# Reduction of the squared activations before the RMS-norm sum: pairwise folding on VectorE, the ones-matmul on TensorE, and their event

A Trainium2 kernel in raw Bass, reviewed for correctness before it was run.

## The reference

~~~python
import jax, jax.numpy as jnp
from jax import lax
import numpy as np
import math
D_MODEL = 1024
BATCH = 1
SEQ = 256
DEPTH = 2
ATTN_HEADS = 8
ATTN_HEAD_DIM = 64
ATTN_WIDTH = ATTN_HEADS * ATTN_HEAD_DIM
IDX_HEADS = 4
IDX_HEAD_DIM = 64
MAX_TOPK = 256
Q_BLOCK = 128
HGRN_HEADS = 4
HGRN_KEY_DIM = 128
HGRN_VAL_DIM = 128
HGRN_F_WIDTH = HGRN_HEADS * HGRN_KEY_DIM
HGRN_WIDTH = HGRN_HEADS * HGRN_VAL_DIM
HGRN_CHUNK = 64
D_FF = -(-8 * D_MODEL // (3 * 256)) * 256
ROPE_THETA = 10000.0
EPS = 1e-6
IN_WIDTHS = (ATTN_WIDTH, ATTN_WIDTH, ATTN_WIDTH,
             IDX_HEADS * IDX_HEAD_DIM, IDX_HEAD_DIM, IDX_HEADS,
             HGRN_F_WIDTH, HGRN_F_WIDTH, HGRN_WIDTH, HGRN_WIDTH,
             D_MODEL, D_MODEL)
D_IN = sum(IN_WIDTHS)
def rmsnorm(x, g):
    xf = x.astype(jnp.float32)
    xf = xf * lax.rsqrt(jnp.mean(xf * xf, axis=-1, keepdims=True) + EPS)
    return xf.astype(x.dtype) * g
def rope_tables(positions, dim):
    inv = ROPE_THETA ** (-jnp.arange(0, dim, 2, dtype=jnp.float32) / dim)
    ang = positions.astype(jnp.float32)[..., None] * inv
    return jnp.cos(ang)[:, :, None, :], jnp.sin(ang)[:, :, None, :]
def apply_rope(x, cos, sin):
    half = x.shape[-1] // 2
    x1 = x[..., :half].astype(jnp.float32)
    x2 = x[..., half:].astype(jnp.float32)
    return jnp.concatenate([x1 * cos - x2 * sin, x2 * cos + x1 * sin], axis=-1).astype(x.dtype)
def dsa_attention(q, k, v, qi, ki, wi):
    B, T, H, Dh = q.shape
    topk = min(MAX_TOPK, T // 4)
    nb = T // Q_BLOCK
    scale = Dh ** -0.5
    key_pos = jnp.arange(T)
    ki32 = ki.astype(jnp.float32)
    gather = jax.vmap(lambda a, i: a[i])
    def to_blocks(a):
        return a.reshape((B, nb, Q_BLOCK) + a.shape[2:]).swapaxes(0, 1)
    def block_fn(args):
        qb, qib, wib, start = args
        qpos = start + jnp.arange(Q_BLOCK)
        visible = key_pos[None, :] <= qpos[:, None]
        rel = jax.nn.relu(jnp.einsum('bqhd,bsd->bqhs', qib.astype(jnp.float32), ki32))
        score = jnp.einsum('bqh,bqhs->bqs', wib.astype(jnp.float32), rel)
        score = jnp.where(visible[None], score, -jnp.inf)
        _, idx = lax.top_k(score, topk)
        k_sel = gather(k, idx).astype(jnp.float32)
        v_sel = gather(v, idx).astype(jnp.float32)
        logits = jnp.einsum('bqhd,bqkhd->bhqk', qb.astype(jnp.float32), k_sel) * scale
        valid = idx <= qpos[None, :, None]
        logits = jnp.where(valid[:, None], logits, -jnp.inf)
        p = jax.nn.softmax(logits, axis=-1)
        return jnp.einsum('bhqk,bqkhd->bqhd', p, v_sel).astype(q.dtype)
    starts = jnp.arange(nb) * Q_BLOCK
    out = lax.map(block_fn, (to_blocks(q), to_blocks(qi), to_blocks(wi), starts))
    return out.swapaxes(0, 1).reshape(B, T, H * Dh)
def hgrn2_chunked(q, k, v, log_f):
    B, T, H, dk = q.shape
    dv = v.shape[-1]
    C = HGRN_CHUNK
    nc = T // C
    def chunks(a):
        return a.reshape(B, nc, C, H, a.shape[-1]).transpose(1, 0, 3, 2, 4)
    b = jnp.cumsum(chunks(log_f), axis=3)
    causal = jnp.tril(jnp.ones((C, C), dtype=bool))
    def step(S, xs):
        qc, kc, vc, bc = xs
        inter = jnp.einsum('bhtd,bhde->bhte', qc * jnp.exp(bc), S)
        diff = bc[:, :, :, None, :] - bc[:, :, None, :, :]
        decay = jnp.exp(jnp.where(causal[:, :, None], diff, -jnp.inf))
        A = jnp.einsum('bhtd,bhsd,bhtsd->bhts', qc, kc, decay)
        intra = jnp.einsum('bhts,bhse->bhte', A, vc)
        b_last = bc[:, :, -1:, :]
        S = jnp.exp(b_last[:, :, 0, :])[..., None] * S + jnp.einsum(
            'bhsd,bhse->bhde', kc * jnp.exp(b_last - bc), vc)
        return S, inter + intra
    S0 = jnp.zeros((B, H, dk, dv), jnp.float32)
    _, o = lax.scan(step, S0, (chunks(q), chunks(k), chunks(v), b))
    return o.transpose(1, 0, 3, 2, 4).reshape(B, T, H, dv)
def first_inputs(seed: int = 0) -> dict:
    key = jax.random.key(seed)
    ks = jax.random.split(key, 16)
    f32 = jnp.float32
    x = jax.random.normal(ks[0], (BATCH, SEQ, D_MODEL), f32)
    offset = jax.random.randint(ks[1], (BATCH, 1), 0, 4096, dtype=jnp.int32)
    positions = offset + jnp.arange(SEQ, dtype=jnp.int32)[None, :]
    res_scale = (2 * DEPTH) ** -0.5
    w_in = jax.random.normal(ks[2], (DEPTH, D_MODEL, D_IN), f32) * D_MODEL ** -0.5
    w_proj_attn = jax.random.normal(ks[3], (DEPTH, ATTN_WIDTH, D_MODEL), f32) * ATTN_WIDTH ** -0.5
    w_proj_hgrn = jax.random.normal(ks[4], (DEPTH, HGRN_WIDTH, D_MODEL), f32) * HGRN_WIDTH ** -0.5
    w_out = jax.random.normal(ks[5], (DEPTH, D_MODEL, D_MODEL), f32) * D_MODEL ** -0.5 * res_scale
    norm_mix = 1.0 + 0.02 * jax.random.normal(ks[6], (DEPTH, D_MODEL), f32)
    norm_ffn = 1.0 + 0.02 * jax.random.normal(ks[7], (DEPTH, D_MODEL), f32)
    q_norm = 1.0 + 0.02 * jax.random.normal(ks[8], (DEPTH, ATTN_HEAD_DIM), f32)
    k_norm = 1.0 + 0.02 * jax.random.normal(ks[9], (DEPTH, ATTN_HEAD_DIM), f32)
    hgrn_norm = 1.0 + 0.02 * jax.random.normal(ks[10], (DEPTH, HGRN_VAL_DIM), f32)
    hgrn_lower_bound = 0.5 * jax.random.normal(ks[11], (DEPTH, HGRN_F_WIDTH), f32)
    w_ffn_in = jax.random.normal(ks[12], (DEPTH, D_MODEL, 2 * D_FF), f32) * D_MODEL ** -0.5
    w_ffn_out = jax.random.normal(ks[13], (DEPTH, D_FF, D_MODEL), f32) * D_FF ** -0.5 * res_scale
    return {"x": x, "positions": positions, "w_in": w_in, "w_proj_attn": w_proj_attn,
            "w_proj_hgrn": w_proj_hgrn, "w_out": w_out, "norm_mix": norm_mix, "norm_ffn": norm_ffn,
            "q_norm": q_norm, "k_norm": k_norm, "hgrn_norm": hgrn_norm,
            "hgrn_lower_bound": hgrn_lower_bound, "w_ffn_in": w_ffn_in, "w_ffn_out": w_ffn_out}
def first_block(x, positions, w_in, w_proj_attn, w_proj_hgrn, w_out, norm_mix, norm_ffn,
              q_norm, k_norm, hgrn_norm, hgrn_lower_bound, w_ffn_in, w_ffn_out):
    B, T, _ = x.shape
    cos, sin = rope_tables(positions, ATTN_HEAD_DIM)
    split_points = list(np.cumsum(IN_WIDTHS)[:-1])
    lb_all = jnp.cumsum(jax.nn.softmax(hgrn_lower_bound.astype(jnp.float32), axis=0), axis=0)
    lb_all = lb_all - lb_all[:1]
    for l in range(DEPTH):
        h = rmsnorm(x, norm_mix[l])
        proj = h @ w_in[l]
        aq, ak, av, iq, ik, iw, hq, hf, hi, hg, ga, gb = jnp.split(proj, split_points, axis=-1)
        aq = apply_rope(rmsnorm(aq.reshape(B, T, ATTN_HEADS, ATTN_HEAD_DIM), q_norm[l]), cos, sin)
        ak = apply_rope(rmsnorm(ak.reshape(B, T, ATTN_HEADS, ATTN_HEAD_DIM), k_norm[l]), cos, sin)
        av = av.reshape(B, T, ATTN_HEADS, ATTN_HEAD_DIM)
        iq = apply_rope(iq.reshape(B, T, IDX_HEADS, IDX_HEAD_DIM), cos, sin) * (IDX_HEAD_DIM ** -0.5)
        ik = apply_rope(ik[:, :, None, :], cos, sin)[:, :, 0, :]
        iw = iw * (IDX_HEADS ** -0.5)
        y_attn = dsa_attention(aq, ak, av, iq, ik, iw)
        lb = lb_all[l].reshape(HGRN_HEADS, HGRN_KEY_DIM)
        hf32 = hf.astype(jnp.float32).reshape(B, T, HGRN_HEADS, HGRN_KEY_DIM)
        log_f = jnp.logaddexp(jnp.log(lb), jnp.log1p(-lb) + jax.nn.log_sigmoid(hf32))
        k_in = -jnp.expm1(log_f)
        q_h = jax.nn.silu(hq.astype(jnp.float32)).reshape(B, T, HGRN_HEADS, HGRN_KEY_DIM)
        v_h = hi.astype(jnp.float32).reshape(B, T, HGRN_HEADS, HGRN_VAL_DIM)
        o = hgrn2_chunked(q_h, k_in, v_h, log_f).astype(x.dtype)
        o = rmsnorm(o, hgrn_norm[l]) * jax.nn.silu(hg.reshape(B, T, HGRN_HEADS, HGRN_VAL_DIM))
        y_hgrn = o.reshape(B, T, HGRN_WIDTH)
        merged = jax.nn.sigmoid(ga) * (y_attn @ w_proj_attn[l]) + jax.nn.sigmoid(gb) * (y_hgrn @ w_proj_hgrn[l])
        x = x + merged @ w_out[l]
        h = rmsnorm(x, norm_ffn[l])
        g, u = jnp.split(h @ w_ffn_in[l], 2, axis=-1)
        x = x + (jax.nn.silu(g) * u) @ w_ffn_out[l]
    return x
DEPTH_2 = 1
D_MIX = D_MODEL
ATTN_WIDTH_2 = D_MIX // 2
HEAD_DIM = 64
N_HEADS = ATTN_WIDTH_2 // HEAD_DIM
CONV_WIDTH = D_MIX - ATTN_WIDTH_2
CONV_GROUPS = CONV_WIDTH // HEAD_DIM
CONV_K = 31
D_IN_2 = 3 * ATTN_WIDTH_2 + N_HEADS + 2 * CONV_WIDTH
D_FF_2 = int(math.ceil((8 * D_MODEL / 3) / 256) * 256)
N_MOD = 6
def rms_norm(x, g):
    xf = x.astype(jnp.float32)
    y = xf * lax.rsqrt(jnp.mean(xf * xf, axis=-1, keepdims=True) + EPS)
    return (y * g.astype(jnp.float32)).astype(x.dtype)
def layer_norm(x, g, b):
    xf = x.astype(jnp.float32)
    mu = jnp.mean(xf, axis=-1, keepdims=True)
    var = jnp.mean(jnp.square(xf - mu), axis=-1, keepdims=True)
    y = (xf - mu) * lax.rsqrt(var + EPS)
    return (y * g.astype(jnp.float32) + b.astype(jnp.float32)).astype(x.dtype)
def fox_attention(q, k, v, log_f):
    B, S, H, Dh = q.shape
    nb = S // Q_BLOCK
    scale = Dh ** -0.5
    cum = jnp.cumsum(log_f, axis=1)
    cum_k = jnp.transpose(cum, (0, 2, 1))[:, :, None, :]
    q_blocks = jnp.transpose(q.reshape(B, nb, Q_BLOCK, H, Dh), (1, 0, 2, 3, 4))
    c_blocks = jnp.transpose(cum.reshape(B, nb, Q_BLOCK, H), (1, 0, 3, 2))
    k_pos = jnp.arange(S, dtype=jnp.int32)
    def one_block(args):
        i, q_blk, c_blk = args
        s = jnp.einsum('bqhd,bkhd->bhqk', q_blk, k).astype(jnp.float32) * scale
        s = s + c_blk[..., None] - cum_k
        q_pos = i * Q_BLOCK + jnp.arange(Q_BLOCK, dtype=jnp.int32)
        mask = k_pos[None, :] <= q_pos[:, None]
        s = jnp.where(mask[None, None], s, -jnp.inf)
        p = jax.nn.softmax(s, axis=-1)
        return jnp.einsum('bhqk,bkhd->bqhd', p.astype(v.dtype), v)
    outs = lax.map(one_block, (jnp.arange(nb, dtype=jnp.int32), q_blocks, c_blocks))
    return jnp.transpose(outs, (1, 0, 2, 3, 4)).reshape(B, S, H * Dh)
def causal_depthwise_conv(u, w, b):
    C = u.shape[-1]
    out = lax.conv_general_dilated(
        u, w[:, None, :].astype(u.dtype), window_strides=(1,), padding=((CONV_K - 1, 0),),
        dimension_numbers=('NWC', 'WIO', 'NWC'), feature_group_count=C)
    return out + b.astype(u.dtype)
def hybrid_mixer(h, w_in, b_f, conv_w, conv_b, conv_ln_g, conv_ln_b, w_o):
    B, S, _ = h.shape
    proj = h @ w_in
    splits = [ATTN_WIDTH_2, 2 * ATTN_WIDTH_2, 3 * ATTN_WIDTH_2, 3 * ATTN_WIDTH_2 + N_HEADS,
              3 * ATTN_WIDTH_2 + N_HEADS + CONV_WIDTH]
    q, k, v, f_logit, conv_val, conv_gate = jnp.split(proj, splits, axis=-1)
    q = q.reshape(B, S, N_HEADS, HEAD_DIM)
    k = k.reshape(B, S, N_HEADS, HEAD_DIM)
    v = v.reshape(B, S, N_HEADS, HEAD_DIM)
    log_f = jax.nn.log_sigmoid((f_logit + b_f).astype(jnp.float32))
    attn = fox_attention(q, k, v, log_f)
    u = conv_val * jax.nn.sigmoid(conv_gate)
    u = causal_depthwise_conv(u, conv_w, conv_b)
    u = jax.nn.silu(layer_norm(u, conv_ln_g, conv_ln_b))
    return jnp.concatenate([attn, u], axis=-1) @ w_o
def swiglu_ffn(h, w_ffn_in, w_ffn_out):
    g, u = jnp.split(h @ w_ffn_in, 2, axis=-1)
    return (jax.nn.silu(g) * u) @ w_ffn_out
def second_inputs(seed: int = 0) -> dict:
    key = jax.random.key(seed)
    ks = jax.random.split(key, 24)
    f32 = jnp.float32
    L, D = DEPTH_2, D_MODEL
    def nrm(k, shape, s):
        return jax.random.normal(k, shape, f32) * s
    x = jax.random.normal(ks[0], (BATCH, SEQ, D), f32)
    c = jax.random.normal(ks[1], (BATCH, D), f32)
    w_in = jnp.concatenate([
        nrm(ks[2], (L, D, 3 * ATTN_WIDTH_2), D ** -0.5),
        nrm(ks[3], (L, D, N_HEADS), 0.5 * D ** -0.5),
        nrm(ks[4], (L, D, 2 * CONV_WIDTH), D ** -0.5),
    ], axis=-1)
    b_f = 2.5 + 0.5 * jax.random.normal(ks[5], (L, N_HEADS), f32)
    conv_w = nrm(ks[6], (L, CONV_K, CONV_WIDTH), CONV_K ** -0.5)
    conv_b = nrm(ks[7], (L, CONV_WIDTH), 0.01)
    conv_ln_g = 1.0 + nrm(ks[8], (L, CONV_WIDTH), 0.05)
    conv_ln_b = nrm(ks[9], (L, CONV_WIDTH), 0.01)
    w_o = nrm(ks[10], (L, D_MIX, D), D_MIX ** -0.5)
    w_ffn_in = nrm(ks[11], (L, D, 2 * D_FF_2), D ** -0.5)
    w_ffn_out = nrm(ks[12], (L, D_FF_2, D), D_FF_2 ** -0.5)
    mix_pre_g = 1.0 + nrm(ks[13], (L, D), 0.05)
    mix_post_g = 1.0 + nrm(ks[14], (L, D), 0.05)
    ffn_pre_g = 1.0 + nrm(ks[15], (L, D), 0.05)
    ffn_post_g = 1.0 + nrm(ks[16], (L, D), 0.05)
    ada_w = nrm(ks[17], (L, D, N_MOD * D), 0.5 * D ** -0.5)
    ada_b = nrm(ks[18], (L, N_MOD * D), 0.01)
    return {"x": x, "c": c, "w_in": w_in, "b_f": b_f, "conv_w": conv_w, "conv_b": conv_b,
            "conv_ln_g": conv_ln_g, "conv_ln_b": conv_ln_b, "w_o": w_o,
            "w_ffn_in": w_ffn_in, "w_ffn_out": w_ffn_out,
            "mix_pre_g": mix_pre_g, "mix_post_g": mix_post_g,
            "ffn_pre_g": ffn_pre_g, "ffn_post_g": ffn_post_g,
            "ada_w": ada_w, "ada_b": ada_b}
def second_block(x, c, w_in, b_f, conv_w, conv_b, conv_ln_g, conv_ln_b, w_o,
              w_ffn_in, w_ffn_out, mix_pre_g, mix_post_g, ffn_pre_g, ffn_post_g,
              ada_w, ada_b):
    c_act = jax.nn.silu(c)
    for i in range(DEPTH_2):
        mod = c_act @ ada_w[i] + ada_b[i]
        sh1, sc1, g1, sh2, sc2, g2 = [m[:, None, :] for m in jnp.split(mod, N_MOD, axis=-1)]
        h = rms_norm(x, mix_pre_g[i]) * (1.0 + sc1) + sh1
        y = hybrid_mixer(h, w_in[i], b_f[i], conv_w[i], conv_b[i], conv_ln_g[i], conv_ln_b[i], w_o[i])
        x = x + g1 * rms_norm(y, mix_post_g[i])
        h = rms_norm(x, ffn_pre_g[i]) * (1.0 + sc2) + sh2
        y = swiglu_ffn(h, w_ffn_in[i], w_ffn_out[i])
        x = x + g2 * rms_norm(y, ffn_post_g[i])
    return x
def setup_inputs(seed=0):
    out = dict(first_inputs(seed))
    for name, value in second_inputs(seed + 1).items():
        if name != "x":
            out[name + "_2"] = value
    return out
def reference(
    x, positions, w_in, w_proj_attn, w_proj_hgrn, w_out, norm_mix, norm_ffn, q_norm, k_norm,
    hgrn_norm, hgrn_lower_bound, w_ffn_in, w_ffn_out, c_2, w_in_2, b_f_2, conv_w_2, conv_b_2,
    conv_ln_g_2, conv_ln_b_2, w_o_2, w_ffn_in_2, w_ffn_out_2, mix_pre_g_2, mix_post_g_2,
    ffn_pre_g_2, ffn_post_g_2, ada_w_2, ada_b_2,
):
    x = first_block(
        x, positions, w_in, w_proj_attn, w_proj_hgrn, w_out, norm_mix, norm_ffn, q_norm, k_norm,
        hgrn_norm, hgrn_lower_bound, w_ffn_in, w_ffn_out,
    )
    return second_block(
        x, c_2, w_in_2, b_f_2, conv_w_2, conv_b_2, conv_ln_g_2, conv_ln_b_2, w_o_2, w_ffn_in_2,
        w_ffn_out_2, mix_pre_g_2, mix_post_g_2, ffn_pre_g_2, ffn_post_g_2, ada_w_2, ada_b_2,
    )
_drawn_inputs = setup_inputs
def setup_inputs(seed=0):
    import zlib
    import numpy as np
    out = dict(_drawn_inputs(seed))
    spreads = {}
    factors = {'norm_mix': 4.07,
     'norm_ffn': 4.4,
     'q_norm': 8.0,
     'k_norm': 8.0,
     'hgrn_norm': 8.0,
     'hgrn_lower_bound': 6.234,
     'conv_b_2': 64.0,
     'conv_ln_g_2': 37.312,
     'conv_ln_b_2': 200.0,
     'mix_pre_g_2': 13.019,
     'mix_post_g_2': 34.224,
     'ffn_pre_g_2': 27.312,
     'ffn_post_g_2': 36.6,
     'ada_b_2': 4.0}
    for name, (base, spread) in spreads.items():
        noise = np.random.default_rng([zlib.crc32(name.encode()), seed]).standard_normal(out[name].shape)
        drawn = base * np.exp(spread * noise) if base else spread * noise
        out[name] = __import__('jax').numpy.asarray(drawn.astype(out[name].dtype))
    for name, factor in factors.items():
        out[name] = (out[name] * factor).astype(out[name].dtype)
    return out
~~~

## The kernel before

This version passed the check below.

Parts that the change does not touch are left out, as marked.

~~~python
import math
from contextlib import ExitStack
import numpy as np
import concourse.bass as bass
from concourse import mybir
F32 = mybir.dt.float32
F32R = mybir.dt.float32r
I32 = mybir.dt.int32
U8 = mybir.dt.uint8
ALU = mybir.AluOpType
ACT = mybir.ActivationFunctionType
AX = mybir.AxisListType.X
P = 128
D = 1024
T = 256
NT = T // P
KC = D // P
DH = 64
H = 8
IH = 4
TOPK = 64
RH = 4
CH = 64
FF = 2816
FS = FF // 256
CONV_K = 31
SCALE = DH ** -0.5
EPS = 1e-6
NEG = -1e30
TAKEN = -3e38
LEVELS = (1, 2, 4, 8, 16, 32, 64)
LEVEL_BANK = (2, 3, 1, 2, 3, 0, 1, 2)
RAW = 6
SPL = 3
UC = 256
COLS = {}
# ... lines 37 to 40 left out
NPAR = sum(n for _, n in COLS.values())
CCOLS = {"ident": (0, 128), "vis": (128, 256), "inv": (384, 32), "eps": (416, 1)}
NCON = 417
W_AQ, W_AK, W_AV, W_IQ, W_IK, W_HQ, W_HF, W_HI, W_HG, W_GA, W_GB = (
    0, 512, 1024, 1536, 1792, 1860, 2372, 2884, 3396, 3908, 4932)
IKW = DH + IH
V_Q, V_K, V_V, V_F, V_VAL, V_GATE = 0, 512, 1024, 1536, 1544, 2056
PADW = T + CONV_K - 1
# ... lines 49 to 77 left out
UNITS = plan_units()
U0 = {b: min(n for n, u in enumerate(UNITS) if u[1] == b) for b in range(3)}
UOUT = {b: min(n for n, u in enumerate(UNITS) if u[0] in ("out", "tout") and u[1] == b) for b in range(3)}
UFF = {b: min(n for n, u in enumerate(UNITS) if u[:2] == ("gate", b)) for b in range(3)}
ADA_LAYER = 12
ADA_STEP = (1, 2, 3, 3, 4, 5, 5, 6, 6, 7, 8, 8)
ADA_STEPS = sorted(set(ADA_STEP))
ADA_GROUPS = [[j for j in range(ADA_LAYER) if ADA_STEP[j] == i] for i in ADA_STEPS]
ADA_AFTER = {UFF[b] + n: ADA_LAYER * b + j for b in range(2)
# ... lines 87 to 89 left out
LANDED = []
# ... lines 91 to 96 left out
NTH_NORM = {1: 0, 3: 1, 4: 2, 5: 3}
# ... lines 98 to 134 left out
BANKS, MOD_FREE = plan_banks()
def build(nc, a, out):
# ... lines 137 to 144 left out
    hl = at("h_lo", [P, KC, T], F32R, 112)
    hn = at("h_norm", [P, KC, T], F32, 120)
    rel = at("rel", [P, IH, T], F32, 120)
    ytm = at("y_tm", [P, NT, 512], F32, 120)
# ... lines 149 to 184 left out
    AT = at("AT", [P, RH, 3, P], F32, 167)
# ... lines 186 to 231 left out
    gqk = small("qk_gain", [P, 2, 2, DH])
    ones = small("ones", [P, P])
    cosT = small("cos", [P, NT, DH])
    sinT = small("sin", [P, NT, DH])
# ... lines 236 to 260 left out
    S = [nc.alloc_psum_tensor(f"stream{i}", [P, 512], F32)[:] for i in range(4)]
    A = [nc.alloc_psum_tensor(f"steps{i}", [P, 512], F32)[:] for i in range(4)]
    sem = nc.alloc_semaphore
    class Event:
        def __init__(self, name, n=1):
            self.sem, self.n, self.seen = sem(name), n, 0
        def at(self, b, i=0):
            return self.sem, b * self.n + i + 1
        def upto(self, b):
            return self.sem, (b + 1) * self.n
    class Lane:
        def __init__(self, name):
            self.sem, self.count, self.last = sem(name), 0, None
        def step(self):
            self.count += 1
            self.last = (self.sem, self.count)
            return self.sem, 1
        def mark(self, event):
            event.seen += 1
            self.last = (event.sem, event.seen)
            return event.sem, 1
    landed = [sem(f"raw_landed{i}") for i in range(RAW)]
    ada_landed = [sem(f"ada_landed{i}") for i in range(2)]
    split_hi, split_lo, unit_done = sem("split_hi"), sem("split_lo"), sem("unit_done")
    def lo_at(m):
        return split_lo, m + 1
    ada_summed, ada_done = sem("ada_summed"), sem("ada_done")
    evac = {"act": sem("evac_by_act"), "dve": sem("evac_by_dve")}
    x_in = [sem(f"x_in{j}") for j in range(4)]
    gains_in, par_in, masks_in, out_done = sem("gains_in"), sem("params_in"), sem("masks_in"), sem("out_done")
    ones_set, cact_set = Event("ones_set"), Event("cact_set")
    rope_arg, rope_trig, lb_exp, lb_set, lb_max = (Event(n) for n in ("rope_arg", "rope_trig", "lb_exp", "lb_set", "lb_max"))
    n_sq, n_ms, n_rs, n_hn, n_hi, n_lo = (Event(n, k) for n, k in (
        ("norm_squares", 4), ("norm_sum", 1), ("norm_rstd", 1), ("norm_out", 4), ("norm_hi", 4), ("norm_lo", 4)))
    n_fold, p_fold = Event("norm_squares_folded", 4), Event("post_squares_folded", 4)
    p_sq, p_ms, p_rs = Event("post_squares", 4), Event("post_sum"), Event("post_rstd")
    x_hi, x_lo, n_rt, rt_set = Event("x_gained_hi", 4), Event("x_gained_lo", 4), Event("rstd_turned"), Event("rstd_of_token_set")
    sg_silu, d_part = Event("gate_silu_set", 2), Event("down_part", 3)
    x_new = Event("x_updated", 4)
    y_copied = Event("y2_copied", 4)
    x2_new = Event("x2_updated", 4)
    g_diag, g_row, g_set = Event("gain_diagonals_set"), Event("gain_rows", 2), Event("gain_rows_set", 2)
    x_turned, x_set, o_sq2, o_rs2 = Event("x_turned", 4), Event("x_tm_set", 4), Event("out_squares", 4), Event("out_rstd", 2)
    x_scaled, x_sq2, x_ms2 = Event("x_tm_scaled_by_act", 2), Event("x_tm_squares"), Event("x_tm_mean_squares")
    p_part, x_rs, x_norm, h_turned = Event("out_part", 3), Event("x_tm_rstd"), Event("x_tm_normed_set", 2), Event("h_turned", 4)
    ada_hi, ada_lo = sem("ada_hi"), sem("ada_lo")
    ada_read = Event("modulation_read", len(ADA_GROUPS))
    evac["mod"] = ada_read.sem
    gains_set, ones_rounded = Event("gains_set"), Event("ones_rounded")
    sh_hi, sh_lo, v_sig, g_silu = (Event(n) for n in ("shift_hi", "shift_lo", "value_gate_set", "shifted_silu_set"))
    i_rot, i_t, iT_set = Event("index_rotated", 2), Event("index_transposed", 2), Event("index_T_set", 2)
    s_mm, s_relu, s_used, s_sel = (Event(n, k) for n, k in (
        ("score_products", 2), ("score_relu", 2), ("relu_used", 2), ("selected", 2)))
    qk_sq, qk_ss, qk_rs, qk_rot, qk_t, qkT_set = (Event(n, k) for n, k in (
        ("qk_squares", 2), ("qk_sums", 2), ("qk_rstd", 2), ("qk_rotated", 2), ("qk_transposed", 4), ("qkT_set", 4)))
    a_lg, a_mx, a_ex, a_pt, a_pte, a_pv, a_y, a_yt, a_hi, a_lo = (Event(n, k) for n, k in (
        ("logits", 8), ("row_max_set", 2), ("probs_set", 8), ("probs_transposed", 6), ("probsT_set", 6),
        ("attended", 2), ("y_scaled", 2), ("y_transposed", 2), ("ya_hi_set", 2), ("ya_lo_set", 2)))
    r_k, r_m, r_lv, r_o, r_sq, r_var, r_rs, r_y, r_hi, r_lo, r_free, r_copy = (
        Event(n, k) for n, k in (
            ("keys_set", 1), ("decayed", 8),
            ("pair_products", 10), ("recurrence_out", 2), ("o_squares", 2), ("o_sum", 2), ("o_rstd", 2),
            ("yh_set", 1), ("yh_hi_set", 1), ("yh_lo_set", 1), ("pairs_taken", 5), ("blocks_copied", 3)))
    k_long, k_pack = Event("keys_decayed", 6), Event("keys_packed", 7)
    flip_set = Event("reversed_ident_set")
# ... lines 326 to 353 left out
    HEAD_ORDER = (0, 2, 1, 3, 4, 6, 5, 7)
# ... lines 355 to 380 left out
    def load(sp, m):
        slot, done = raw[m % RAW], landed[m % RAW]
        if m >= RAW:
            sp.wait_ge(*lo_at(m - RAW))
        kind, b, name, c, w = UNITS[m]
        if kind == "merge":
            half = slot.rearrange("p (k n) -> p k n", n=UC)
            sp.dma_start(half[:, 0:4, :], block_cols(a["w_proj_attn"], b, c, w)).then_inc(done, 16)
            sp.dma_start(half[:, 4:8, :], block_cols(a["w_proj_hgrn"], b, c, w)).then_inc(done, 16)
        elif kind in ("down", "tout"):
            src = a["w_ffn_out"][b] if b < 2 else a["w_ffn_out_2"][0] if kind == "down" else a["w_o_2"][0]
            sp.dma_start(slot.rearrange("p (k n) -> p k n", n=D),
                         src.rearrange("(k p) n -> p k n", p=P)[:, 2 * name:2 * name + 2, :]).then_inc(done, 16)
        else:
            src = {"tm": "w_in", "tw": "w_in", "fm": "w_in", "out": "w_out", "gate": "w_ffn_in", "up": "w_ffn_in"}[kind]
# ... lines 396 to 398 left out
            sp.dma_start(slot[:, 0:held(m)].rearrange("p (k n) -> p k n", n=w),
                         block_cols(a[src], 0 if b == 2 else b, c, w)[:, ks, :]).then_inc(done, 16)
    ctx = ExitStack()
    block = ctx.enter_context(nc.Block())
# ... lines 403 to 423 left out
    def _(pe):
        cur = [0]
        def three(dst, w_h, w_l, x_h, x_l, start, stop):
            pe.matmul(dst, w_h, x_h, start=start, stop=False, skip_group_check=True)
            pe.matmul(dst, w_h, x_l, start=False, stop=False, skip_group_check=True)
            return pe.matmul(dst, w_l, x_h, start=False, stop=stop, skip_group_check=True)
        def merge_half(m, half):
            hi = wh[m % SPL].rearrange("p (k n) -> p k n", k=KC)
# ... lines 432 to 459 left out
        def stream(count, before=None, between=None):
            for _ in range(count):
# ... lines 462 to 483 left out
                if kind == "tm":
                    for t in range(NT):
                        ts = slice(P * t, P * t + P)
                        for k in range(KC):
                            ready(k)
                            dst = bank(m)[:, UC * t:UC * t + w]
                            pe.matmul(dst, hh[:, k, ts], hi[:, k, :], start=k == 0, stop=False)
                            pe.matmul(dst, hl[:, k, ts], hi[:, k, :], start=False, stop=False)
                            mm = pe.matmul(dst, hh[:, k, ts], lo[:, k, :], start=False, stop=k == KC - 1)
                elif kind == "tw":
                    k0 = 0 if first_half(UNITS[m]) else 4
                    for t, k in in_order(NT, 4):
                        ts = slice(P * t, P * t + P)
                        ready(k0 + k)
                        dst = bank(m, t)[:, 0:w]
                        pe.matmul(dst, h_h[:, k0 + k, ts], hi[:, k, :], start=k0 + k == 0, stop=False)
                        pe.matmul(dst, h_l[:, k0 + k, ts], hi[:, k, :], start=False, stop=False)
                        mm = pe.matmul(dst, h_h[:, k0 + k, ts], lo[:, k, :], start=False, stop=k0 + k == KC - 1)
                elif kind == "merge":
                    for half in range(2):
# ... lines 504 to 533 left out
                                   k == 0 and (n == 0 or own or not by_pair), k == KC - 1)
                        if between and n and k % 2:
                            between(k // 2)
                mm.then_inc(unit_done, 1)
        def half_unit(n):
            m = cur[0]
            if n == 0:
                pe.wait_ge(*lo_at(m))
                for e, c in BANKS[m][1]:
                    pe.wait_ge(evac[e], c)
            hi = wh[m % SPL].rearrange("p (k n) -> p k n", k=KC)
            lo = wl[m % SPL].rearrange("p (k n) -> p k n", k=KC)
            for k in range(KC):
                ws = (slice(None), k, slice(P * n, P * n + P))
                mm = three(bank(m)[:, T * n:T * n + T], hi[ws], lo[ws], hh[:, k, :], hl[:, k, :], k == 0, k == KC - 1)
            if n:
                mm.then_inc(unit_done, 1)
                cur[0] += 1
        def modulation(b, g):
            if g == 0:
                pe.wait_ge(*ones_rounded.at(b))
                pe.wait_ge(evac[MOD_FREE[b][0]], MOD_FREE[b][1])
            if b or g:
                pe.wait_ge(ada_read.sem, len(ADA_GROUPS) * b + g)
            for n, j in enumerate(ADA_GROUPS[g]):
                pe.wait_ge(ada_lo, ADA_LAYER * b + j + 1)
                dst = S[3][:, UC * n:UC * n + UC]
                pe.matmul(dst, ones_r, ada_h[:, j % 4, :], start=True, stop=False)
                pe.matmul(dst, ones_r, ada_l[:, j % 4, :], start=False, stop=True).then_inc(ada_done, 1)
        def norm_sum(ni):
            for j in range(4):
                pe.wait_ge(*n_fold.at(ni, j))
                mm = pe.matmul(A[0][:, 0:T], ones, hn[:, 2 * j, :], start=j == 0, stop=j == 3)
            mm.then_inc(n_ms.sem, 1)
        def square_sum(ni, j):
            pe.wait_ge(*n_sq.at(ni, j))
            for k in (2 * j, 2 * j + 1):
                mm = pe.matmul(A[0][:, 0:T], ones, hn[:, k, :], start=k == 0, stop=k == KC - 1)
            if j == 3:
                mm.then_inc(n_ms.sem, 1)
        def normed(ni, pairs=range(4)):
            return {2 * j: [n_lo.at(NTH_NORM[ni], j)] for j in pairs}
        def gained(ni, pairs=range(4)):
            return {2 * j: [x_lo.at(ni, j)] for j in pairs}
        def transposes(dst_banks, src, ev, chunks):
            for c in range(chunks):
                for t in range(NT):
                    mm = pe.transpose(dst_banks[c // 2][:, T * (c % 2) + P * t:T * (c % 2) + P * t + P],
                                      src[:, t, P * c:P * c + P], ident)
                if c % 2 == 1 or chunks == 1:
                    mm.then_inc(ev.sem, 1)
        def attend(b, qt, free):
            n_s = P * (qt + 1)
            qs = slice(P * qt, P * qt + P)
            B = A
            for x in free:
                pe.wait_ge(*x)
            for n, h in enumerate(HEAD_ORDER):
                if (b, qt, n) == (2, 1, 4):
                    yield
                    pe.wait_ge(*a_lo.at(2, 0))
                o = DH * (h % 2)
                dst = logit_bank(B, h)[:, 0:n_s]
                if b == 2:
                    mm = pe.matmul(dst, qa[0:DH + H, h, qs], ka[0:DH + H, h, 0:n_s], start=True, stop=True)
                else:
                    mm = pe.matmul(dst, qT[o:o + DH, h // 2, qs], kT[o:o + DH, h // 2, 0:n_s], start=True, stop=True)
                if n % 2:
                    mm.then_inc(a_lg.sem, 1)
# ... lines 603 to 661 left out
        def gain_rows(i):
# ... lines 663 to 665 left out
            for c in range(KC):
                mm = pe.matmul(row_bank[i][c // 4][:, P * (c % 4):P * (c % 4) + P], ones, gain_diag[:, c, :], start=True, stop=True)
                if c % 4 == 3:
                    mm.then_inc(g_row.sem, 1)
# ... lines 670 to 683 left out
        def high_parts_first():
# ... lines 685 to 691 left out
            for j in range(4):
                pairs = [(n, k) for n in range(2) for k in (2 * j, 2 * j + 1)]
                pe.wait_ge(*n_hi.at(NTH_NORM[5], j))
                for n, k in pairs:
                    out, ws = bank(m)[:, T * n:T * n + T], (slice(None), k, slice(P * n, P * n + P))
                    pe.matmul(out, hi[ws], hh[:, k, :], start=k == 0 and n == 0, stop=False, skip_group_check=True)
                    pe.matmul(out, lo[ws], hh[:, k, :], start=False, stop=False, skip_group_check=True)
                pe.wait_ge(*n_lo.at(NTH_NORM[5], j))
                for n, k in pairs:
                    out, ws = bank(m)[:, T * n:T * n + T], (slice(None), k, slice(P * n, P * n + P))
                    mm = pe.matmul(out, hi[ws], hl[:, k, :], start=False, stop=k == KC - 1, skip_group_check=True)
            mm.then_inc(unit_done, 1)
        def feed_forward(b):
# ... lines 705 to 722 left out
        def first_unit():
# ... lines 724 to 726 left out
            for k in range(4):
                if k % 2 == 0:
                    pe.wait_ge(*x_hi.at(0, k // 2))
                for t in range(NT):
                    pe.matmul(bank(0, t)[:, 0:w], hh[:, k, P * t:P * t + P], hi[:, k, :], start=k == 0, stop=False)
            for k in range(4):
                if k % 2 == 0:
                    pe.wait_ge(*x_lo.at(0, k // 2))
                for t in range(NT):
                    pe.matmul(bank(0, t)[:, 0:w], hl[:, k, P * t:P * t + P], hi[:, k, :], start=False, stop=False)
            pe.wait_ge(*lo_at(0))
            for k in range(4):
                for t in range(NT):
                    mm = pe.matmul(bank(0, t)[:, 0:w], hh[:, k, P * t:P * t + P], lo[:, k, :], start=False, stop=False)
            mm.then_inc(unit_done, 1)
            cur[0] = 1
        def mixer(b):
            ni = 2 * b
            if b:
                stream(1, gained(ni, (0, 1)))
            else:
                first_unit()
            norm_sum(ni)
            stream(1, gained(ni, (2, 3)))
            pe.wait_ge(*n_rs.at(ni))
            for t in range(NT):
                mm = pe.transpose(A[3][:, P * t:P * t + P], rs[:, P * t:P * t + P], ident)
# ... lines 754 to 763 left out
            for qt in range(NT):
                n_s = P * (qt + 1)
                banks = (A[2], A[3]) if qt == 0 else (A[0], A[1])
                for h in range(IH):
                    rows = slice(DH * (h % 2), DH * (h % 2) + DH)
                    mm = pe.matmul(banks[h % 2][:, T * (h // 2):T * (h // 2) + n_s],
                                   iqT[rows, h // 2, P * qt:P * qt + P], ikT[rows, 0:n_s], start=True, stop=True)
                mm.then_inc(s_mm.sem, 1)
            stream(2)
# ... lines 773 to 802 left out
            for t in range(NT):
                for c in range(RH):
                    mm = pe.matmul(A[t][:, P * c:P * c + P], hk[:, t, c, :], hq[:, c, P * t:P * t + P], start=True, stop=True)
                mm.then_inc(r_lv.sem, 1)
            for i in range(8):
# ... lines 808 to 817 left out
                for c in range(RH):
                    if i < 7:
                        h = 2 ** i
                        mm = pe.matmul(level_bank(i)[:, c, :], kp[i % 2][:, c, :],
                                       qp[:, c, :].rearrange("p (n two h) -> p n two h", two=2, h=h)[:, :, 1, :],
                                       start=True, stop=True)
                    else:
                        mm = pe.matmul(level_bank(i)[:, c, :], hk[:, 0, c, :], qp[:, c, P:T], start=True, stop=True)
                mm.then_inc(r_lv.sem, 1)
                if i == 1:
                    pe.wait_ge(*r_diag.upto(b))
                    pe.wait_ge(*evacuated(unit(b, "hi1")))
                    pe.wait_ge(*flip_set.at(b))
                    pe.matmul(A[0][:, :], flip, v[:, 1, :], start=True, stop=True).then_inc(r_back.sem, 1)
            stream(1)
            pe.wait_ge(*r_free.upto(b))
            pe.wait_ge(*r_copy.upto(b))
            for c in range(RH):
                dst = A[2 + c // 2][:, T * (c % 2):T * (c % 2) + T]
                pe.matmul(dst, v[:, 0, P * c:P * c + P], AT[:, c, 0:3:2, :], start=True, stop=False, skip_group_check=True)
                mm = pe.matmul(dst[:, P:T], v_back[:, P * c:P * c + P], AT[:, c, 1, :], start=False, stop=True,
                               skip_group_check=True)
                if c % 2:
                    mm.then_inc(r_o.sem, 1)
            for i in range(2):
                pe.wait_ge(*r_sq.at(b, i))
                pe.matmul(A[i][:, :], ones, scr[:, 2 * i:2 * i + 2, :].rearrange("p c t -> p (c t)"), start=True,
                          stop=True).then_inc(r_var.sem, 1)
            stream(1)
            first_merges(b)
# ... lines 848 to 884 left out
        pe.wait_ge(*c_fold.at(0))
        mm = pe.matmul(conv_bank[:, T:2 * T], ones, hn2[:, 0, :], start=True, stop=True)
        mm.then_inc(c_ms.sem, 1)
        next(second)
# ... lines 889 to 891 left out
        pe.wait_ge(*c_fold2.at(0))
        mm = pe.matmul(conv_bank[:, 0:T], ones, scr[:, 0, :], start=True, stop=True)
        mm.then_inc(c_var.sem, 1)
        stream(1)
# ... lines 896 to 900 left out
    def _(act):
# ... lines 902 to 932 left out
        def b2(m):
            return bank(m).rearrange("p (c t) -> p c t", c=2)
        def rstd(dst, src, n, ev_in, ev_out, load=True):
            if load:
                act.preload_act_table_set("natural_log_exp_and_others")
# ... lines 938 to 943 left out
        def shifted_in(dst, m, func, event):
            act.wait_ge(*evacuated(m))
            for c in range(2):
                ins = f(dst[:, c, :], dst[:, c, :], func, bias=sbias[:, 0, c:c + 1])
                ins.then_inc(*(lane.mark(event) if c else lane.step()))
        def gained_hi(ni, g, j):
            dst = hh if ni in (0, 2) else xg_h if ni < 4 else xs_h[:, :, 0:T]
            for k in (2 * j, 2 * j + 1):
                ins = f(dst[:, k, :], xT[:, k, :], ACT.Copy, scale=g(k))
                ins.then_inc(*(lane.mark(x_hi) if k % 2 else lane.step()))
        def square(ni, j):
            f(hn[:, 2 * j:2 * j + 2, :], xT[:, 2 * j:2 * j + 2, :], ACT.Square).then_inc(*lane.mark(n_sq))
        def normed_hi(ni):
            for j in range(4):
                act.wait_ge(*n_hn.at(NTH_NORM[ni], j))
                if ni < 4:
                    f(hh[:, 2 * j:2 * j + 2, :], hn[:, 2 * j:2 * j + 2, :], ACT.Copy).then_inc(*lane.mark(n_hi))
                else:
                    for k in (2 * j, 2 * j + 1):
# ... lines 963 to 1026 left out
        def attend(b, qt):
            n_s = P * (qt + 1)
            B = A
# ... lines 1030 to 1059 left out
        def feed_forward(b):
            if b < 2:
                f(ones_r, ones, ACT.Copy).then_inc(*lane.mark(ones_rounded))
            for i in range(FS):
                tick()
                if scaled_after(UNITS[here()]):
                    if i == 0:
                        rstd(rs, A[0][:, 0:T], D, n_ms.at(2 * b + 1), n_rs)
                    act.wait_ge(*evacuated(here()))
                    f(sg[i % 2], sg[i % 2], ACT.Silu).then_inc(*lane.mark(sg_silu))
# ... lines 1070 to 1097 left out
        def mixer(b, x_ready):
# ... lines 1099 to 1117 left out
            split_ahead()
            rstd(rs, A[0][:, 0:T], D, n_ms.at(2 * b), n_rs, load=b > 0)
            if b == 0:
                act.wait_ge(*rope_arg.at(0))
# ... lines 1122 to 1299 left out
        split_ahead()
        rstd(rs, A[0][:, 0:T], D, n_ms.at(4), n_rs)
        def diagonals(n):
            for j in range(8 * n, min(8 * n + 8, CONV_K)):
# ... lines 1304 to 1383 left out
    def _(dve):
        lane = Lane("dve_lane")
        cur = [0]
        tt, ts_, stt = dve.tensor_tensor, dve.tensor_scalar, dve.scalar_tensor_tensor
        def split(m):
            if m >= len(UNITS):
                return
            dve.wait_ge(split_hi, m + 1)
            if m >= SPL:
                dve.wait_ge(unit_done, m - SPL + 1)
            n = held(m)
            tt(wl[m % SPL][:, 0:n], raw[m % RAW][:, 0:n], wh[m % SPL][:, 0:n].bitcast(F32), ALU.subtract)\
                .then_inc(split_lo, 1)
            lane.last = lo_at(m)
        def step():
            cur[0] += 1
        def split_ahead(behind=(0,)):
            for n in behind:
                split(cur[0] - 1 + SPL - n)
        def tick(n=1):
            for _ in range(n):
                step()
                split_ahead()
        def here():
            return cur[0] - 1
        def unit_in(m=None):
            dve.wait_ge(unit_done, (here() if m is None else m) + 1)
        def emptied():
            lane.last = (evac["dve"], BANKS[here()][2])
            return evac["dve"], 1
        def fold(j, squares, done):
            dve.wait_ge(*squares)
            tt(hn[:, 2 * j, :], hn[:, 2 * j, :], hn[:, 2 * j + 1, :], ALU.add).then_inc(*lane.mark(done))
        def shift_lo(i):
            dve.wait_ge(*sh_hi.at(i))
            tt(xs_l[:, :, T:T + 2], mod[:, 3 * i, :].unsqueeze(2).broadcast_to([P, KC, 2]),
               xs_h[:, :, T:T + 2].bitcast(F32), ALU.subtract).then_inc(*lane.mark(sh_lo))
        def shifted_evac(dst, i, done):
            unit_in()
            for c in range(2):
                tt(dst[:, c, :], bank(here(), c)[:, 0:T], rs, ALU.mult).then_inc(*lane.step())
            for c in range(2):
                ins = dve.tensor_copy(sbias[:, i, c:c + 1], bank(here(), c)[:, T:T + 1])
                ins.then_inc(*(emptied() if c and done else lane.step()))
        def gained_lo(ni, g, j):
            hi, lo = (hh, hl) if ni in (0, 2) else (xg_h, xg_l) if ni < 4 else (xs_h[:, :, 0:T], xs_l[:, :, 0:T])
            dve.wait_ge(*x_hi.at(ni, j))
            for k in (2 * j, 2 * j + 1):
                ins = stt(lo[:, k, :], xT[:, k, :], g(k), hi[:, k, :].bitcast(F32), ALU.mult, ALU.subtract)
                ins.then_inc(*(lane.mark(x_lo) if k % 2 else lane.step()))
        def squares_folded(ni, pairs=range(4)):
            for j in pairs:
                fold(j, n_sq.at(ni, j), n_fold)
        def scaled_evac(dst, by=rs):
            unit_in()
            tt(dst, bank(here()).rearrange("p (c t) -> p c t", c=2), by.unsqueeze(1).broadcast_to([P, 2, T]), ALU.mult)\
                .then_inc(*emptied())
        def normalise(ni, g, shift=None):
            def low(j):
                dve.wait_ge(*n_hi.at(NTH_NORM[ni], j))
                if shift:
                    for k in (2 * j, 2 * j + 1):
                        ins = stt(hl[:, k, :], hn[:, k, :], shift(k), hh[:, k, :].bitcast(F32), ALU.add, ALU.subtract)
                        ins.then_inc(*(lane.mark(n_lo) if k % 2 else lane.step()))
                    return
                tt(hl[:, 2 * j:2 * j + 2, :], hn[:, 2 * j:2 * j + 2, :], hh[:, 2 * j:2 * j + 2, :].bitcast(F32),
                   ALU.subtract).then_inc(*lane.mark(n_lo))
            dve.wait_ge(*n_rs.at(ni))
            for k in range(KC):
                ins = stt(hn[:, k, :], xT[:, k, :], g(k), rs, ALU.mult, ALU.mult)
                ins.then_inc(*(lane.mark(n_hn) if k % 2 else lane.step()))
                if k % 2 and k > 1:
                    low(k // 2 - 1)
            low(3)
        def summed_low(b, g):
            for j in ADA_GROUPS[g]:
                n = ADA_LAYER * b + j + 1
                dve.wait_ge(ada_hi, n)
                if n > 4:
                    dve.wait_ge(ada_done, n - 4)
                tt(ada_l[:, j % 4, :], ada_sum[:, j % 4, :], ada_h[:, j % 4, :].bitcast(F32), ALU.subtract).then_inc(ada_lo, 1)
                lane.last = (ada_lo, n)
        def modulation(b, g):
# ... lines 1467 to 1540 left out
        def attend(b, qt, bias):
            n_s = P * (qt + 1)
            B = A
# ... lines 1544 to 1665 left out
        def mixer(b):
            if b == 0:
                for j in range(4):
                    gained_lo(0, lambda k: pc("norm_mix", k), j)
                split(1)
                squares_folded(0)
                dve.wait_ge(par_in, 48)
                setup_rope()
# ... lines 1674 to 1750 left out
            longer_blocks(0)
            tt(flip, ident[:, ::-1], ones, ALU.mult).then_inc(*lane.mark(flip_set))
            tick()
            dve.wait_ge(*flip_set.at(b))
# ... lines 1755 to 1789 left out
            def gate_a(j):
                tt(mixa[j % 2], bank(UOUT[b] - 4 + j, 0), ga[:, 2 * j:2 * j + 2, :].rearrange("p c t -> p (c t)"), ALU.mult)\
                    .then_inc(*lane.step())
            for j in range(2):
                dve.wait_ge(*m_half.at(b, j))
                gate_a(j)
            for j in range(4):
                step()
                unit_in()
                gs = slice(2 * j, 2 * j + 2)
                if j >= 2:
                    dve.wait_ge(*g_lo.at(b, j - 2))
                    gate_a(j)
                dve.wait_ge(*lane.last)
                tt(mixb, bank(here(), 1), gb[:, gs, :].rearrange("p c t -> p (c t)"), ALU.mult).then_inc(*emptied())
                dve.wait_ge(*lane.last)
                tt(mixa[j % 2], mixa[j % 2], mixb, ALU.add).then_inc(*lane.mark(g_mix))
                dve.wait_ge(*g_hi.at(b, j))
                tt(hl[:, gs, :].rearrange("p c t -> p (c t)"), mixa[j % 2],
                          hh[:, gs, :].rearrange("p c t -> p (c t)").bitcast(F32), ALU.subtract).then_inc(*lane.mark(g_lo))
                if j != 2:
                    split_ahead(range(j // 3, -1, -1))
            for j in range(4):
                step()
                unit_in()
                x = xT[:, 2 * j:2 * j + 2, :].rearrange("p c t -> p (c t)")
                tt(x, bank(here()), x, ALU.add).then_inc(*emptied())
                gained_lo(2 * b + 1, lambda k: pc("norm_ffn", 8 * b + k), j)
                if j < 3:
                    split_ahead()
                squares_folded(2 * b + 1, range(j - 1, j + j // 3) if j else ())
            split_ahead()
            feed_forward(b)
            if b:
                shift_lo(0)
            next_gain = (lambda k: gain[:, 0, k:k + 1]) if b else (lambda k: pc("norm_mix", 8 + k))
            for j in range(4):
                if j < 3:
                    dve.wait_ge(*d_part.at(b, j))
                else:
                    unit_in()
                x = xT[:, 2 * j:2 * j + 2, :].rearrange("p c t -> p (c t)")
                tt(x, A[j], x, ALU.add).then_inc(*lane.mark(x_new))
                if j:
                    gained_lo(2 * b + 2, next_gain, j - 1)
            gained_lo(2 * b + 2, next_gain, 3)
            squares_folded(2 * b + 2)
            split_ahead()
        def setup_lb():
            b0, b1 = pc("lb", 0, 4), pc("lb", 4, 4)
            m = lbt[:, 3, :]
            tt(m, b0, b1, ALU.max).then_inc(*lane.step())
            dve.wait_ge(*lane.last)
            tt(lbt[:, 0, :], b0, m, ALU.subtract).then_inc(*lane.step())
            tt(lbt[:, 1, :], b1, m, ALU.subtract).then_inc(*lane.mark(lb_max))
            dve.wait_ge(*lb_exp.at(0))
            tt(lbt[:, 2, :], lbt[:, 0, :], lbt[:, 1, :], ALU.add).then_inc(*lane.step())
            dve.wait_ge(*lane.last)
            dve.reciprocal(lbt[:, 2, :], lbt[:, 2, :]).then_inc(*lane.step())
            dve.wait_ge(*lane.last)
            for l in range(2):
# ... lines 1851 to 1858 left out
        def setup_rope():
            two_pi, parts = 2 * math.pi, []
            rest = two_pi
            for shift in (5, 13, 21):
                p_ = math.floor(rest * 2 ** shift) / 2 ** shift
                parts.append(p_)
                rest -= p_
            parts.append(float(np.float32(rest)))
            magic = 1.5 * 2 ** 23
            dve.tensor_copy(posf, posi).then_inc(*lane.step())
# ... lines 1869 to 1872 left out
            for i, (dst, turn, add) in enumerate(((sinT[:, :, 32:64], 0.0, 0.0), (cosT[:, :, 0:32], 0.25, math.pi / 2))):
# ... lines 1874 to 1878 left out
                src = ang
                for p_ in parts:
                    dve.wait_ge(*lane.last)
                    stt(r, k, -p_, src, ALU.mult, ALU.add).then_inc(*lane.step())
# ... lines 1883 to 1888 left out
        def setup_tables():
# ... lines 1890 to 1892 left out
            dve.wait_ge(*lane.last)
        dve.memset(ones, 1.0).then_inc(*lane.mark(ones_set))
        split(0)
        dve.wait_ge(gains_in, 16)
# ... lines 1897 to 1899 left out
        dve.wait_ge(*n_rs.at(4))
        shifted_evac(sgate, 0, True)
        normalise(4, lambda k: gain[:, 0, k:k + 1], lambda k: mod[:, 0, k:k + 1])
        split_ahead()
# ... lines 1904 to 1916 left out
        step()
        shifted_evac(cv[:, 2:4, :], 1, True)
        dve.wait_ge(*lane.last)
        dve.wait_ge(*v_sig.at(0))
# ... lines 1921 to 1935 left out
        for t in range(NT):
            s = slice(P * t, P * t + P)
            dve.tensor_tensor_scan(lfa[:, s], ones[0:8, :], lfm[:, s], lfa[:, P * t - 1:P * t] if t else 0.0,
                                      ALU.mult, ALU.add).then_inc(*(lane.mark(c_cum) if t else lane.step()))
            dve.wait_ge(*lane.last)
# ... lines 1941 to 2004 left out
        dve.wait_ge(*x_set.upto(0))
        parts = [gained_out(0, 0), gained_out(0, 1)]
        for j in range(2):
            finished(0, j, parts[j])
        parts += [gained_out(0, 2), gained_out(0, 3)]
        for j in range(2, 4):
            finished(0, j, parts[j])
        dve.wait_ge(*x_sq2.at(0))
        tt(rest_x, sum_x[:, 0:4:2], sum_x[:, 1:4:2], ALU.add).then_inc(*lane.mark(x_ms2))
# ... lines 2014 to 2035 left out
        feed_forward(2)
        parts = [gained_out(1, j) for j in range(3)]
        finished(1, 0, parts[0])
        parts.append(gained_out(1, 3))
        for j in range(1, 4):
            finished(1, j, parts[j])
    ctx.close()
def _params(i):
# ... lines 2044 to 2047 left out
    b_f[0:H, 0] = i["b_f_2"][0]
    parts = [cols(i[n]) for n in ("norm_mix", "norm_ffn", "hgrn_norm", "hgrn_lower_bound", "mix_pre_g_2",
                                  "mix_post_g_2", "ffn_pre_g_2", "ffn_post_g_2", "ada_b_2", "conv_b_2",
                                  "conv_ln_g_2", "conv_ln_b_2", "c_2")]
    return np.ascontiguousarray(np.concatenate(parts + [conv, b_f], axis=1))
def _constants():
    con = np.zeros((P, NCON), np.float32)
# ... lines 2055 to 2066 left out
_WEIGHTS = ["w_in", "w_proj_attn", "w_proj_hgrn", "w_out", "w_ffn_in", "w_ffn_out", "w_in_2", "w_o_2",
            "w_ffn_in_2", "w_ffn_out_2", "ada_w_2"]
def kernel(**inputs):
# ... lines 2070 to 2082 left out
    for name in _WEIGHTS:
        arrays[name] = np.ascontiguousarray(i[name])
    nc = bacc.Bacc("TRN2", target_bir_lowering=False, num_devices=1)
    aps = {k: nc.dram_tensor("in_" + k, x.shape, mybir.dt.from_np(x.dtype), kind="ExternalInput").ap()
           for k, x in arrays.items()}
    out = nc.dram_tensor("out", (T, D), F32, kind="ExternalOutput").ap()
# ... lines 2089 to 2092 left out
~~~

## The change

The RMS norms sum squares over the eight 128-channel chunks of `hn`. VectorE now adds them in three wide tree steps of two chunks each, so that only `hn[:, 0:2, :]` remains to be summed over partitions. TensorE then needs two fp32 matmuls with `ones` instead of four, behind a single `n_fold` event per norm. The old per-pair `fold` helper and the event `p_fold` are dropped, and the output-projection loop calls the new fold for the first half at `j == 2` and for the second half at `j == 3`.

~~~diff
--- before.py
+++ after.py
@@ -291,9 +291,9 @@
     ones_set, cact_set = Event("ones_set"), Event("cact_set")
     rope_arg, rope_trig, lb_exp, lb_set, lb_max = (Event(n) for n in ("rope_arg", "rope_trig", "lb_exp", "lb_set", "lb_max"))
     n_sq, n_ms, n_rs, n_hn, n_hi, n_lo = (Event(n, k) for n, k in (
         ("norm_squares", 4), ("norm_sum", 1), ("norm_rstd", 1), ("norm_out", 4), ("norm_hi", 4), ("norm_lo", 4)))
-    n_fold, p_fold = Event("norm_squares_folded", 4), Event("post_squares_folded", 4)
+    n_fold = Event("norm_squares_folded")
     p_sq, p_ms, p_rs = Event("post_squares", 4), Event("post_sum"), Event("post_rstd")
     x_hi, x_lo, n_rt, rt_set = Event("x_gained_hi", 4), Event("x_gained_lo", 4), Event("rstd_turned"), Event("rstd_of_token_set")
     sg_silu, d_part = Event("gate_silu_set", 2), Event("down_part", 3)
     x_new = Event("x_updated", 4)
@@ -560,12 +560,11 @@
                 dst = S[3][:, UC * n:UC * n + UC]
                 pe.matmul(dst, ones_r, ada_h[:, j % 4, :], start=True, stop=False)
                 pe.matmul(dst, ones_r, ada_l[:, j % 4, :], start=False, stop=True).then_inc(ada_done, 1)
         def norm_sum(ni):
-            for j in range(4):
-                pe.wait_ge(*n_fold.at(ni, j))
-                mm = pe.matmul(A[0][:, 0:T], ones, hn[:, 2 * j, :], start=j == 0, stop=j == 3)
-            mm.then_inc(n_ms.sem, 1)
+            pe.wait_ge(*n_fold.at(ni))
+            pe.matmul(A[0][:, 0:T], ones, hn[:, 0, :], start=True, stop=False)
+            pe.matmul(A[0][:, 0:T], ones, hn[:, 1, :], start=False, stop=True).then_inc(n_ms.sem, 1)
         def square_sum(ni, j):
             pe.wait_ge(*n_sq.at(ni, j))
             for k in (2 * j, 2 * j + 1):
                 mm = pe.matmul(A[0][:, 0:T], ones, hn[:, k, :], start=k == 0, stop=k == KC - 1)
@@ -1410,11 +1409,8 @@
             dve.wait_ge(unit_done, (here() if m is None else m) + 1)
         def emptied():
             lane.last = (evac["dve"], BANKS[here()][2])
             return evac["dve"], 1
-        def fold(j, squares, done):
-            dve.wait_ge(*squares)
-            tt(hn[:, 2 * j, :], hn[:, 2 * j, :], hn[:, 2 * j + 1, :], ALU.add).then_inc(*lane.mark(done))
         def shift_lo(i):
             dve.wait_ge(*sh_hi.at(i))
             tt(xs_l[:, :, T:T + 2], mod[:, 3 * i, :].unsqueeze(2).broadcast_to([P, KC, 2]),
                xs_h[:, :, T:T + 2].bitcast(F32), ALU.subtract).then_inc(*lane.mark(sh_lo))
@@ -1430,11 +1426,15 @@
             dve.wait_ge(*x_hi.at(ni, j))
             for k in (2 * j, 2 * j + 1):
                 ins = stt(lo[:, k, :], xT[:, k, :], g(k), hi[:, k, :].bitcast(F32), ALU.mult, ALU.subtract)
                 ins.then_inc(*(lane.mark(x_lo) if k % 2 else lane.step()))
-        def squares_folded(ni, pairs=range(4)):
-            for j in pairs:
-                fold(j, n_sq.at(ni, j), n_fold)
+        def squares_folded(ni, parts=range(2)):
+            for i in parts:
+                dve.wait_ge(*n_sq.at(ni, 2 * i + 1))
+                tt(hn[:, 4 * i:4 * i + 2, :], hn[:, 4 * i:4 * i + 2, :], hn[:, 4 * i + 2:4 * i + 4, :], ALU.add).then_inc(*lane.step())
+            if 1 in parts:
+                dve.wait_ge(*lane.last)
+                tt(hn[:, 0:2, :], hn[:, 0:2, :], hn[:, 4:6, :], ALU.add).then_inc(*lane.mark(n_fold))
         def scaled_evac(dst, by=rs):
             unit_in()
             tt(dst, bank(here()).rearrange("p (c t) -> p c t", c=2), by.unsqueeze(1).broadcast_to([P, 2, T]), ALU.mult)\
                 .then_inc(*emptied())
@@ -1816,9 +1816,9 @@
                 tt(x, bank(here()), x, ALU.add).then_inc(*emptied())
                 gained_lo(2 * b + 1, lambda k: pc("norm_ffn", 8 * b + k), j)
                 if j < 3:
                     split_ahead()
-                squares_folded(2 * b + 1, range(j - 1, j + j // 3) if j else ())
+                squares_folded(2 * b + 1, (j - 2,) if j >= 2 else ())
             split_ahead()
             feed_forward(b)
             if b:
                 shift_lo(0)
~~~

## The check

The check is the build for the chip, then a run in the instruction-level simulator with its race detector on. The run must end, and the outputs must be finite and agree with the reference within bounds. The ways it can end:

A. it passes
B. a data race: two accesses to the same memory (SBUF, PSUM or DRAM) that nothing orders, a PSUM bank conflict among them
C. a semaphore race: a wait that different increments can meet, or an increment or clear that is not ordered with a wait and can change what the wait sees
D. deadlock or hang: instructions wait on each other for ever, whether the build finds the cycle, the simulator stops, or the run times out
E. NaN or inf turns up in an output or on the way
F. wrong values: finite, but they differ from the reference by more than the check allows
G. a read of memory that was never written or still holds another tile's data, or an access out of bounds
H. the build refuses the kernel: no space, an operand or instruction that the hardware rules do not allow, or a check of the builder such as low-precision accumulation
I. the chip stops the program with an error

## The review, before the run

**Arithmetic and slices.** Part 0 does `hn[0:2] += hn[2:4]` and part 1 does `hn[4:6] += hn[6:8]`. The last add does `hn[0:2] += hn[4:6]`. Chunk 0 then holds s0+s2+s4+s6 and chunk 1 holds s1+s3+s5+s7. `norm_sum` multiplies both by `ones` with start True/False and stop False/True, so all eight chunks are counted once. Output and first input coincide exactly, and the other input is disjoint. Every operand is a [128, 2, 256] slice inside the eight chunks and starts at partition 0.

**ACT to DVE.** `square` marks `n_sq` once per pair, in order. Part i reads pairs 2i and 2i+1 and waits `n_sq.at(ni, 2 * i + 1)`, that is pair 1 and pair 3. That covers every chunk it reads.

**DVE on itself.** The final add reads what part 1 just wrote and what part 0 wrote earlier. `dve.wait_ge(*lane.last)` holds part 1's lane count. Part 0 also used `lane.step()`, with a lower count on the same in-order engine, so one wait covers both. This holds when the parts are split over `j == 2` and `j == 3` as well. The mark at `j == 3` reaches `lane.last` only after the wait.

**Counts of `n_fold`.** The event now has n=1, so `at(ni)` is ni+1. Marks happen only when `1 in parts`. The visible calls are ni=0 at the start of `mixer(0)`, ni=1 and 3 in the output loops, and ni=2 and 4 after the down projections. They come in the order 0, 1, 2, 3, 4, one mark each, giving values 1 to 5. In the output loop `(j - 2,) if j >= 2 else ()` yields (), (), (0,), (1,), so there is exactly one mark per trip of `b`.

**Deadlock.** At `j == 2` the old code waited for square pair 1 and the new code waits for the same. At `j == 3` both wait for pair 3. The old wait for pair 0 at `j == 1` disappears. `gained_lo` keeps its own `x_hi` wait, and `split` keeps `split_hi` and `unit_done`. TensorE used to wait for the last fold before finishing `norm_sum`; now it waits for it before starting, and no fold depends on an earlier matmul of that group. No new cycle appears.

**Reuse of `hn`** (`rel` and `y_tm` share its address). `n_ms` is still incremented by the last matmul. `normalise` writes `hn` after `n_rs`, which follows `n_ms`, which follows `n_fold`. The final add cannot start before both parts have completed, so the reads of chunks 2, 3, 6 and 7 are also behind `n_fold`. Later writers are ordered at least as strongly as before.

**PSUM.** The same columns `A[0][:, 0:T]` are used with one accumulation group. The start comes later than before, so bank reuse is no looser.

**Numerics.** Only the fp32 order of summation changes, at rounding level. A top-k swap is conceivable only where two index scores nearly tie.

**Least trust.** The removed names `fold` and `p_fold`, and the narrowed `n_fold`, deserve the least trust. A use in code not shown would be a NameError, or a wait such as `n_fold.at(ni, 3)` that points too high. A hidden call with the old pair numbers 2 or 3 would slice past chunk 7. The visible tail gives little reason to expect one. The convolution has its own `c_fold` over `hn2`, and the last block's later norms run token-major through `o_sq2`, `x_sq2` and `x_ms2`. `square_sum` reads `n_sq` directly and does not use `n_fold`.

Chances: A 93%, B 1.5%, C 0.5%, D 1.5%, E 0.3%, F 1.2%, G 0.3%, H 1.5%, I 0.2%.

Forecast: A

## The result

The version passed the check. It also gave the right result on a Trainium2 chip.

## Which parts matter

Each of these was run through the same check:

- the change without its part at lines 564 to 567 (from `for j in range(4):`) of the kernel before: deadlocked ("DeadlockException: Deadlock detected! / simulate(): machine quiescent with 30 timeline(s) still parked — deadlock: /   core 0 I-11086: parked on SemWait { wait: SyncWait { sync_type: semaphore, id: 126, ant_name: Some("rope_trig"), wait_mode: sem_ge_imm, wait_value: Some(1), wait_reg: None }, receive_overhead_ns: 7 }")
- the change without its part at lines 1414 to 1416 (from `def fold(j, squares, done):`) of the kernel before: passed the check

## Why

The version passes because the three VectorE adds, the single event and the two matmuls agree on counts and on which chunks they touch.

**The event count.** `n_fold = Event("norm_squares_folded")` has n=1, so `at(ni)` waits for ni + 1. The only mark is behind `if 1 in parts:`. In the code shown, norms 0, 2 and 4 call `squares_folded` with both parts. Norms 1 and 3 call it with `(0,)` at `j == 2` and `(1,)` at `j == 3`. That is one mark per norm, reaching 1 to 5 in order.

The run that left out lines 564 to 567 shows how tightly this binds. It keeps the old loop `pe.wait_ge(*n_fold.at(ni, j))` with the n=1 event, so norm 0 waits for 1, 2, 3 and 4.

- **Waiter.** On TensorE, `norm_sum(0)` follows `first_unit()` and precedes the next `stream`.
- **Holder.** On VectorE, `squares_folded(0)` makes mark 1. Mark 2 comes only from `squares_folded(2 * b + 1, ...)` at `j == 3` of the output loop, much later in its queue and behind `unit_in()` waits for units that TensorE streams after `norm_sum(0)`.
- **Result.** TensorE waits for a second mark that VectorE cannot make until TensorE goes on.

ScalarE's `rstd(rs, A[0][:, 0:T], D, n_ms.at(2 * b), n_rs, load=b > 0)` is handed the `n_ms` that TensorE never raises, and it stands before the `rope_arg` wait. That fits the message, which names a wait on "rope_trig": it is a later symptom, not the origin. The lines that mark and await `rope_trig` are left out, and only one of the 30 parked timelines is named, so this last link is inferred.

**ScalarE to VectorE.** Part i reads pairs 2i and 2i+1 and waits `n_sq.at(ni, 2 * i + 1)`. ScalarE marks pairs in order, so the wait covers both. Waiting on `n_sq.at(ni, i)` would let part 1 start after pair 1, while it reads pairs 2 and 3 (not run).

**VectorE on its own results.** The last add reads what both parts wrote. The Trainium skill, page "VectorE: DVE Perf Modes", says that program order on this engine does not make a read-after-write safe. `dve.wait_ge(*lane.last)` supplies the semaphore. Both parts use `lane.step()`, and the lane reaches the awaited count only when every earlier step has incremented it, so one wait covers both, even when other lane work lies between them. Dropping the wait would lose that argument (not run).

**VectorE to TensorE.** The mark sits on the last add, so the chunks 0 and 1 that the matmuls read are final. Chunk 0 holds s0+s2+s4+s6 and chunk 1 holds s1+s3+s5+s7. The flags `start=True, stop=False` and `start=False, stop=True` form one group over `A[0][:, 0:T]`.

**Reuse of `hn`.** `normalise` waits for `n_rs`, which rests on `n_ms` and so on `n_fold`. By then all reads of chunks 2 to 7 are finished.

**Removed names.** Leaving the `fold` helper in place also passed, so its removal has no effect on the result. The passing build and run show no remaining use of `p_fold` that matters.

The evidence does not settle the margin of the new summation order, or whether the wait on `lane.last` is needed for the check to pass.

## On a chip

Nothing is left open on the basic question, since this version also gave the right result on a Trainium2 chip. One timing-sensitive place in the change is VectorE reading its own fresh sums; the Trainium skill, page "VectorE: DVE Perf Modes", reports stale same-engine reads on silicon between consecutive operations without a semaphore, and `dve.wait_ge(*lane.last)` provides one.

## The review in hindsight

The forecast was right, and the count of `n_fold` decided it: one mark per norm, waits ni + 1, and `(j - 2,) if j >= 2 else ()` giving exactly one closing mark in each output loop. The review also named the right weak spot, a wait such as `n_fold.at(ni, 3)` "that points too high". The run that kept the old `norm_sum` loop deadlocked in that way.

The argument for part 0 was also right: it rests on both parts using `lane.step()`, with part 0 at "a lower count on the same in-order engine". The lane count is what carries it, since the lane's semaphore cannot reach part 1's count until part 0's increment has arrived. In-order issue alone would not be enough, because a skill page says it does not protect a same-engine read-after-write.

The worry about hidden uses of `fold` and `p_fold` was fair given the lines left out, and the passing run closed it.

## What to carry to other kernels

When an event's marks per round change, recompute every wait on it from the new formula and compare it with the marks made by that point, since one loop left with the old index deadlocked here. Read a deadlock message as one parked wait among many: the semaphore it names may lie downstream of the miscounted one. When work is regrouped into a tree on VectorE, check that a semaphore wait covers every partial result the last step reads, because program order alone does not.
